# A change to a kernel

A Trainium2 kernel in raw Bass. Each change is traced through the code before it is run; then its result is given, and at the end why.

## The inputs

From the reference program:

~~~python
D_MODEL = 1024
BATCH = 1
SEQ = 512
DEPTH = 2
GRID_W = 64
CTX_LEN = 256
EPS = 1e-6
N_MOD = 6
HY_WIDTH = 512
HY_ORDER = 2
HY_BANDS = 16
HY_EMB = 1 + 2 * HY_BANDS
HY_FFN = 64
SHORT_K = 3
HY_FAST_DECAY = 0.3
HY_SLOW_DECAY = 1.5
HY_TARGET = 1e-2
MLA_HEADS = 8
QK_NOPE = 64
QK_ROPE = 32
V_DIM = 64
Q_LORA = 384
KV_LORA = 256
ROPE_PAIRS = QK_ROPE // 4
ROPE_BASE = 10000.0
ATTN_SCALE = (QK_NOPE + QK_ROPE) ** -0.5
Q_BLOCK = 128
N_GROUPS = 8
EXP_PER_GROUP = 8
N_EXPERTS = N_GROUPS * EXP_PER_GROUP
TOP_K = 2
D_EXPERT = 256
MOE_BLOCK = 128
HY_COLS = (HY_ORDER + 1) * HY_WIDTH
MLA_END = HY_COLS + Q_LORA + KV_LORA + QK_ROPE
IN_COLS = MLA_END + 2 * D_MODEL
kernel_name = "hyena_mla_hier_moe_dit_trunk"
~~~

The reference program's inputs, by name, type and shape:

~~~text
x: float32 [1, 512, 1024]
c: float32 [1, 1024]
ctx: float32 [1, 256, 1024]
c_ctx: float32 [1024]
w_ada: float32 [2, 1024, 6144]
b_ada: float32 [2, 6144]
norm1_g: float32 [2, 1024]
w_in: float32 [2, 1024, 4256]
q_norm_g: float32 [2, 384]
kv_norm_g: float32 [2, 256]
w_uq: float32 [2, 384, 768]
w_ukv: float32 [2, 256, 1024]
sc_w: float32 [2, 3, 1536]
sc_b: float32 [2, 1536]
flt_w1: float32 [2, 33, 64]
flt_b1: float32 [2, 64]
flt_freq: float32 [2, 64]
flt_w2: float32 [2, 64, 64]
flt_b2: float32 [2, 64]
flt_w3: float32 [2, 64, 2048]
flt_bias: float32 [2, 2, 512]
w_hy_o: float32 [2, 512, 1024]
w_mla_o: float32 [2, 512, 1024]
w_out: float32 [2, 1024, 1024]
norm2_g: float32 [2, 1024]
w_router_g: float32 [2, 1024, 8]
b_router_g: float32 [2, 8]
w_router_e: float32 [2, 1024, 64]
b_router_e: float32 [2, 64]
w_gate_e: float32 [2, 64, 1024, 256]
w_up_e: float32 [2, 64, 1024, 256]
w_down_e: float32 [2, 64, 256, 1024]
final_g: float32 [1024]
~~~

## The kernel

This version passes the check below. Parts that the changes do not touch are left out, as marked.

~~~python
import itertools
import math
from contextlib import ExitStack, contextmanager
import concourse.bass as bass
from concourse import mybir
import numpy as np
F32 = mybir.dt.float32
I32 = mybir.dt.int32
ACT = mybir.ActivationFunctionType
ALU = mybir.AluOpType
AX = mybir.AxisListType
P = 128
D = 1024
KC = D // P
SEQ, CTX = 512, 256
TOK = SEQ + CTX
XT, CT = SEQ // P, CTX // P
TT = TOK // P
DEPTH = 2
EPS = 1e-6
N_MOD = 6
GRID_W = 64
HW = 512
HC = HW // P
# ... lines 25 to 30 left out
QC, KVC = QL // P, KVL // P
# ... lines 32 to 38 left out
NE = NG * EG
DE = 256
SLOTS = 64
# ... lines 42 to 105 left out
def stage(nc, name, signals, buffers=()):
    with ExitStack() as ctx:
        mine = {n: ctx.enter_context(nc.sbuf_tensor(f"{name}_{n}", shape, dt[0] if dt else F32))
                for n, shape, *dt in buffers}
        sems = {n: nc.alloc_semaphore(f"{name}_{n}") for n in signals}
# ... lines 111 to 113 left out
        with nc.Block() as block:
            yield block, {**mine, **sems}
        ended_signals.extend(sems.values())
class Chain:
    def __init__(self, eng, sem, start=0):
        self.eng, self.sem, self.n = eng, sem, start
    def __call__(self, ins):
        self.n = self.n + 1
        ins.then_inc(self.sem, 1)
        self.eng.wait_ge(self.sem, self.n)
def refined_rsqrt(nc, link, root, var, tmp):
    link(nc.vector.reciprocal(root, root))
    link(nc.vector.tensor_tensor(tmp, root, root, ALU.mult))
    link(nc.vector.scalar_tensor_tensor(tmp, tmp, -0.5, var, ALU.mult, ALU.mult))
    link(nc.vector.scalar_tensor_tensor(root, tmp, 1.5, root, ALU.add, ALU.mult))
# ... lines 129 to 135 left out
ADA_RING, ADA_COLS = 4, 512
def of_layer(l):
    return slice(l * FFN, (l + 1) * FFN)
def ada_load(sp, a, w, loaded, g):
    l, blk = divmod(g, N_MOD * D // ADA_COLS)
    src = a["w_ada"].rearrange("l (c p) n -> l p c n", p=P)[l, :, :, blk * ADA_COLS:(blk + 1) * ADA_COLS]
    sp.dma_start(w[:, g % ADA_RING], src).then_inc(loaded[g % ADA_RING], 16)
def prepare_stage(nc, m, a, consts, dram, rows_l, rows_g):
    RING, COLS = ADA_RING, ADA_COLS
    per = COLS // P
    BLOCKS = N_MOD * D // COLS
    sets = [(l, t) for l in range(DEPTH) for t, _, _ in spans(l < DEPTH - 1)]
    items = [(i, l, t, o) for i, (l, t) in enumerate(sets) for o in range(2)]
    NI = len(items)
    NF = 2 * HC
    first_ada = [RING]
    for _, _, t, _ in items:
        first_ada.append(first_ada[-1] + (4 if t else 3))
    assert first_ada[NI] == DEPTH * BLOCKS
    lengths = [(SEQ, CTX)[t] for _, _, t, _ in items]
    tiles = [n // P for n in lengths]
# ... lines 157 to 162 stand in the diff
        if k + 1 < NI:
            shared += [("taps", k + 1, g) for g in range(NF)]
    place = {what: n for n, what in enumerate(shared)}
# ... lines 166 to 181 stand in the diff
        def bank(n):
            return 2 + n % 2
        def ada_wait(eng, g):
            if g >= 0:
                eng.wait_ge(s["mod_done"], g + 1)
        @block.sync
        def _(sp):
            def decay(t):
                sp.dma_start(s[f"decay{t}"][:], consts[f"decay_{'xc'[t]}"].rearrange("(q p) n -> p q n", p=P)).then_inc(s[f"decay{t}_in"], 16)
            def dft(t):
                src = consts["dft_c"].rearrange("e (j p) k -> p e j k", p=P) if t else consts["taps_dft"].rearrange("e p k -> p e k")
                sp.dma_start(s[f"dft{t}"][:], src).then_inc(s[f"dft{t}_in"], 16)
# ... lines 194 to 205 left out
            for g in range(RING, DEPTH * BLOCKS):
                sp.wait_ge(s["rows_done"], g - RING + 1)
# ... lines 208 to 211 left out
            for t in range(TT):
                src = a["x"][0, t * P:(t + 1) * P] if t < XT else a["ctx"][0, (t - XT) * P:(t - XT + 1) * P]
                sp.dma_start(m.resid[:, t], src).then_inc(m.tokens_in, 16)
        @block.tensor
        def _(pe):
            def ada(g):
                pe.wait_ge(loaded[g % RING], 16 * (g // RING + 1))
# ... lines 219 to 224 left out
                last.then_inc(s["rows_done"], 1)
# ... lines 226 to 339 left out
        def _(act):
            def squares(k):
                for g in range(NF):
                    e, q = divmod(g, HC)
                    act.wait_ge(s["f_done"], NF * k + g + 1)
                    if NF * k + g >= 2:
                        act.wait_ge(s["sq_done"], NF * k + g - 1)
                    nc.scalar.activation(s["sq"][:, g % 2, 0:lengths[k]], taps_of[:, k % 2, e, q, 0:lengths[k]], ACT.Square,
                                         accum_out=ss[:, k % 2, g:g + 1]).then_inc(s["sq_done"], 1)
            def root(k):
                act.wait_ge(s["var_done"], k + 1)
                nc.scalar.activation(rn[:, k % 2], s["var"][:], ACT.Sqrt).then_inc(s["root_done"], 1)
            def backward(k):
                act.wait_ge(s["inverse_done"], k + 1)
                for q in range(HC):
                    b = taps_of[:, k % 2, 1, q, 0:lengths[k]]
                    nc.scalar.mul(b, b, rn[:, k % 2, HC + q:HC + q + 1]).then_inc(s["t_done"], 1)
            def turned_out(k):
# ... lines 358 to 360 left out
                for g in range(0, 2 * tiles[k], 2):
                    part, j = divmod(g, tiles[k])
                    act.wait_ge(s["tr_done"], turned[k] + g + 1)
                    nc.scalar.activation(f[:, part, j], m.ps[:, bank(place["turn", k, g])], ACT.Copy).then_inc(s["tr_evac_a"], 1)
            def other(k, j, part):
# ... lines 366 to 370 left out
                if unit >= 1:
                    act.wait_ge(s[folded], unit)
                nc.scalar.activation(s["other"][:, part], m.ps[:, 6 + part], ACT.Copy).then_inc(s["other_done"], 1)
            def evacuate(g):
                act.wait_ge(s["rows_done"], g + 1)
# ... lines 376 to 381 stand in the diff
            for at, n, src in rows_l:
                act.dma_start(s["table"][at:at + n, 0:DEPTH], src).then_inc(s["rows_in"], 16)
            act.dma_start(m.ones[:], consts["ones"]).then_inc(s["rows_in"], 16)
            act.wait_ge(s["c_turned"], 1)
            act.wait_ge(s["sil_zeroed"], 1)
# ... lines 387 to 390 left out
            for l in range(DEPTH):
                last = nc.scalar.activation(m.cols[:, l, 0:R_ALL], m.ps[:, 2, l * P:l * P + R_ALL], ACT.Copy)
# ... lines 393 to 399 left out
            root(0)
# ... lines 401 to 403 left out
            for k in range(NI):
# ... lines 405 to 407 left out
                if k + 1 < NI:
                    squares(k + 1)
                    root(k + 1)
                    evacuate(g + 1)
                    backward(k + 1)
                    other(k, 0, 0)
                else:
                    other(k, 0, 0)
                    other(k, 0, 1)
# ... lines 417 to 423 stand in the diff
                    other(k, 1, 0)
                    other(k, 1, 1)
                elif k + 1 < NI:
                    evacuate(g + 2)
                    other(k, 0, 1)
                    evacuate(g + 3)
        @block.gpsimd
        def _(pool):
            for unit, (k, j) in enumerate(units):
                i, l, t, o = items[k]
                ready = unit + 1 if t else first_unit[k] + 2
# ... lines 435 to 442 stand in the diff
            def decayed(k):
                i, l, t, o = items[k]
                if k >= 2:
                    dve.wait_ge(s["tr_done"], turned[k - 1])
                if t:
                    dve.wait_ge(s["decay1_in"], 16)
                for g in range(NF):
                    e, q = divmod(g, HC)
                    dve.wait_ge(s["h3_done"], NF * k + g + 1)
                    nc.vector.tensor_tensor(taps_of[:, k % 2, e, q, 0:lengths[k]], m.ps[:, bank(place["taps", k, g]), 0:lengths[k]],
                                            s[f"decay{t}"][:, q], ALU.mult).then_inc(s["f_done"], 1)
            def inverse_norm(k):
                r = rn[:, k % 2]
                dve.wait_ge(s["sq_done"], NF * (k + 1))
                nc.vector.memset(taps_of[:, k % 2, 1, :, 0:1], 0.0)
                nc.vector.tensor_scalar_add(s["var"][:], ss[:, k % 2], EPS).then_inc(s["var_done"], 1)
                dve.wait_ge(s["root_done"], k + 1)
                refined_rsqrt(nc, link, r, s["var"][:], s["tmp"][:])
                dve.sem_inc(s["inverse_done"], 1)
            def combine(k):
                g, n = taps_of[:, k % 2], lengths[k]
                for q in range(HC):
                    dve.wait_ge(s["t_done"], HC * k + q + 1)
                    last = nc.vector.scalar_tensor_tensor(g[:, 0, q, 0:n], g[:, 0, q, 0:n], rn[:, k % 2, q:q + 1], g[:, 1, q, 0:n], ALU.mult, ALU.add)
# ... lines 467 to 473 left out
            def turned_out(k):
# ... lines 475 to 477 left out
                for g in range(1, 2 * tiles[k], 2):
                    part, j = divmod(g, tiles[k])
                    dve.wait_ge(s["tr_done"], turned[k] + g + 1)
                    nc.vector.tensor_copy(f[:, part, j], m.ps[:, bank(place["turn", k, g])]).then_inc(s["tr_evac_v"], 1)
            def fold(k, j, part):
# ... lines 483 to 485 left out
                if items[k][2] == 0:
                    even = taps_of[:, k % 2, 0, 2 * part:2 * part + 2]
                    if j == 0:
                        dve.wait_ge(s["other_done"], copies[unit] - 1 + part)
                        nc.vector.tensor_tensor(even[:, 0], m.ps[:, 4 + part], s["other"][:, part], ALU.add)
                        nc.vector.tensor_tensor(even[:, 1], m.ps[:, 4 + part], s["other"][:, part], ALU.subtract).then_inc(s[folded], 1)
                        return
                    for p in range(2):
                        if part == 0 and unit >= 3:
                            dve.wait_ge(h_out[p], 16 * (unit // 2))
# ... lines 496 to 506 left out
                if unit >= 2:
                    dve.wait_ge(h_out[unit % 2], 16 * (unit // 2))
                dve.wait_ge(s["other_done"], copies[unit] - 1 + part)
                nc.vector.tensor_tensor(out[:, unit % 2, 0, part], m.ps[:, 4 + part], s["other"][:, part], ALU.add)
                nc.vector.tensor_tensor(out[:, unit % 2, 1, part], m.ps[:, 4 + part], s["other"][:, part],
                                        ALU.subtract).then_inc(s[folded], 1)
            def columns(g):
                l, blk = divmod(g, BLOCKS)
                dve.wait_ge(s["cols_done"], g + 1)
                nc.vector.tensor_reduce(m.mod[:, l, :, blk * per:(blk + 1) * per].rearrange("p s j -> p j s"),
                                        m.ps[:, g % 2].rearrange("p (j q r) -> p j r q", q=4, r=32)[:, :, 0:2], AX.X, ALU.add).then_inc(s["mod_done"], 1)
            def biases(l):
                dve.wait_ge(s["mod_done"], (l + 1) * BLOCKS)
                for t in range(2):
                    last = nc.vector.tensor_tensor(m.mod[:, l, t], m.mod[:, l, t], m.cols[:, l, R_ADA:R_ADA + N_MOD * KC], ALU.add)
                link(last)
                for t in range(2):
# ... lines 524 to 529 stand in the diff
            for k in range(2):
                dve.wait_ge(s["mlp_done"], k + 1)
                link(nc.vector.tensor_scalar(x, m.ps[:, 4 + 2 * k:6 + 2 * k].rearrange("p b n -> p (b n)")[:, 0:TOK],
                                             s["vec"][:, 2 * k:2 * k + 1], s["vec"][:, 1:2], ALU.add, ALU.mult))
                link(nc.vector.tensor_scalar(kk, x, 1.0 / TWO_PI, ROUND, ALU.mult, ALU.add))
# ... lines 535 to 548 left out
            for k in range(NI):
# ... lines 550 to 552 left out
                if k + 1 < NI:
# ... lines 554 to 558 left out
                    columns(g + 1)
                else:
                    fold(k, 0, 0)
                    fold(k, 0, 1)
                    columns(g)
# ... lines 564 to 569 stand in the diff
                if k + 1 < NI and tiles[k] // 2 > 1:
                    fold(k, 0, 1)
                    split(k + 1)
                    fold(k, 1, 0)
                    fold(k, 1, 1)
                elif k + 1 < NI:
                    split(k + 1)
                    fold(k, 0, 1)
                    columns(g + 2)
            biases(1)
def mod_row(dram, l, t, part):
    return dram["mod"][l, t, part].partition_broadcast(P)
def gain_row(dram, l, t, k):
# ... lines 583 to 667 stand in the diff
def blend(nc, m, l, a, dram, s, homes, streams, out):
    work = [(t, at // P + j) for t, at, n in streams for j in range(n // P)]
    NT = len(work)
    final = out is not None
    y, g, spread, ss, var, tmp, r = (homes[name] for name in ("y", "g", "spread", "ss", "var", "tmp", "r"))
    gated, scaled, sq = homes["gated"], homes["scaled"], homes["sq"]
# ... lines 674 to 680 left out
        for t, _, _ in streams:
# ... lines 682 to 684 left out
    def sync(sp):
        sp.wait_ge(s["late_done"], 1)
        for j, (t, tile) in enumerate(work):
            for k in range(2):
                at = k * TOK + tile * P
                sp.dma_start(y[j][:, k], dram["y"][at:at + P]).then_inc(s[f"y{j}_in"], 16)
# ... lines 691 to 695 left out
    def gpsimd(pool):
        for j, (t, tile) in enumerate(work):
            for k in range(2):
                nc.gpsimd.tensor_scalar(spread[:, j, k], m.ident[:], m.weight[:, k, tile:tile + 1], None, ALU.mult).then_inc(s["weights_spread"], 1)
    def tensor(pe):
        def sums(j):
            pe.wait_ge(s["weights_spread"], 2 * j + 2)
            pe.wait_ge(s[f"y{j}_in"], 32)
# ... lines 704 to 723 left out
    def scalar(act):
        def square(j):
            act.wait_ge(s["added"], j + 1)
            if j >= 1:
                act.wait_ge(s["sq_done"], j)
            nc.scalar.activation(sq[:], m.resid[:, work[j][1]], ACT.Square, accum_out=ss[:, j:j + 1]).then_inc(s["sq_done"], 1)
        def root(j):
            act.wait_ge(s["chain"], 5 * j + 1)
            nc.scalar.activation(r[:, j:j + 1], var[:, j:j + 1], ACT.Sqrt).then_inc(s["root_done"], 1)
        def scale(j):
            act.wait_ge(s["chain"], 5 * j + 5)
            if j >= 2:
                act.wait_ge(s["tr_done"], j - 1)
            nc.scalar.mul(scaled[:, j % 2], m.resid[:, work[j][1]], r[:, j:j + 1]).then_inc(s["scaled"], 1)
        def keep(j):
            t, tile = work[j]
            act.wait_ge(s["tr_done"], j + 1)
            for c in range(ACT_CHUNKS):
                last = nc.scalar.activation(homes["u"][:, c, tile * P:(tile + 1) * P], m.ps[:, 4 + 2 * (j % 2) + c // 4, (c % 4) * P:(c % 4 + 1) * P],
                                            ACT.Identity, scale=m.gain[:, l + 1, t, 0, c:c + 1], bias=m.mod[:, l + 1, t, c:c + 1])
            last.then_inc(s["evac_a"], 1)
# ... lines 745 to 754 left out
    def vector(dve):
        link = Chain(dve, s["chain"])
# ... lines 757 to 768 left out
        def add(j):
            dve.wait_ge(s["gain_done"], j + 1)
            resid = m.resid[:, work[j][1]]
            nc.vector.tensor_tensor(resid, resid, gated[:, j % 2], ALU.add).then_inc(s["added"], 1)
        def keep(j):
            t, tile = work[j]
            dve.wait_ge(s["tr_done"], j + 1)
            for c in range(ACT_CHUNKS, KC):
                last = nc.vector.tensor_scalar(homes["u"][:, c, tile * P:(tile + 1) * P], m.ps[:, 4 + 2 * (j % 2) + c // 4, (c % 4) * P:(c % 4 + 1) * P],
                                               m.gain[:, l + 1, t, 0, c:c + 1], m.mod[:, l + 1, t, c:c + 1], ALU.mult, ALU.add)
            last.then_inc(s["evac_v"], 1)
# ... lines 780 to 798 left out
    w, loaded = early
# ... lines 800 to 802 left out
def hyena_in_stage(nc, m, l, w_in, streams, early, then):
    n_tok = sum(n for _, _, n in streams)
    tiles = n_tok // P
    NT = 3 * HC
# ... lines 807 to 809 left out
    w, loaded = early
    u11, u12, u21, u22 = (m.u[:, k * KH:(k + 1) * KH, n * H:(n + 1) * H] for k in range(2) for n in range(2))
    with stage(nc, f"hyin{l}", ["t1_done", "t2_done", "t3_done", "t4_done", "s1_done", "s2_done", "s3_done", "s4_done",
# ... lines 813 to 830 left out
        def _(sp):
            sp.wait_ge(s["p4_done"], 2)
            hyena_in_loads(w_in, l, early, 2)(sp)
            then(sp)
        @block.gpsimd
        def _(pool):
            for i in range(NP):
                a11, a12, a21, a22 = weights(i)
                weights_in(pool, i)
                before(pool, "p5_done", i)
                nc.gpsimd.tensor_tensor(s1, a21, a22, ALU.add).then_inc(s["s1_done"], 1)
                pool.wait_ge(s["s1_done"], i + 1)
                before(pool, "p6_done", i)
                nc.gpsimd.tensor_tensor(s2, s1, a11, ALU.subtract).then_inc(s["s2_done"], 1)
                pool.wait_ge(s["s2_done"], i + 1)
                before(pool, "p3_done", i)
                nc.gpsimd.tensor_tensor(s4, a12, s2, ALU.subtract).then_inc(s["s4_done"], 1)
                nc.gpsimd.tensor_tensor(a21, a11, a21, ALU.subtract).then_inc(s["s3_done"], 1)
# ... lines 849 to 897 left out
        def _(act):
            def turned_out(k):
                act.wait_ge(s["tr_done"], k + 1)
                dst = m.v if k < HC else m.x1
                for half in range(2):
                    a, b = 4 * half, min(4 * half + 4, tiles)
                    if a < b:
                        ins = nc.scalar.activation(dst[:, a:b, (k % HC) * P:(k % HC + 1) * P],
                                                   m.ps[:, 4 + half, 0:(b - a) * P].rearrange("p (j c) -> p j c", c=P),
                                                   ACT.Copy)
                        ins.then_inc(s["tr_evac"], 1 if tiles > 4 else 2)
            def middle(k):
                dst = s["conv"][:, k % 2] if k < 2 * HC else m.x2[:, k - 2 * HC]
                if 2 <= k < 2 * HC:
                    act.wait_ge(s["tr_done"], k - 1)
                nc.scalar.activation(dst[:, 0:n_tok], s["c"][:, (k // 2) % 2, k % 2], ACT.Identity,
                                     scale=col(R_SCW + NT, k), bias=col(R_SCB, k)).then_inc(s["mid_done"], 1)
            for i in range(NP):
                act.wait_ge(s["p1_done"], i + 1)
                before(act, "c21_done", i)
                nc.scalar.activation(s["p1"][:], m.ps[:, B1, 0:H], ACT.Copy).then_inc(s["p1_kept"], 1)
                if i >= 1:
                    middle(2 * i - 1)
                if 1 <= i <= HC:
                    turned_out(2 * i - 2)
# ... lines 923 to 981 left out
    buf, loaded = early[name]
# ... lines 983 to 987 left out
def latent_units(l):
# ... lines 989 to 995 left out
    units = [(i, *part) for step in steps for of in step for i, part in of]
# ... lines 997 to 1000 left out
    w, loaded = latent["w"], latent["in"]
    cols = slice(QL, QL + KVL) if k else slice(0, QL)
    sp.dma_start(w[:, :, cols], w_in[l].rearrange("(c p) n -> p c n", p=P)[:, :, Q0:KR0][:, :, cols]).then_inc(loaded[k], 16)
def conv_stage(nc, m, l, streams, consts, dram, early, w_in, latent):
# ... lines 1005 to 1009 left out
    sems = ["dft1_in", "idft0_in", "idft1_in", "h1_in", "fwd_done", "other_done", "z_done", "z_joined", "products_done", "u_done", "sine_done", "dve", "y_done", "inv_done", "evac",
# ... lines 1011 to 1013 left out
    units, ahead_of, behind = latent_units(l)
    own = [name for t, _, _ in streams for name in (f"dft{t}", f"h{t}", f"idft{t}") if name not in early]
    bufs = [(name, conv_shape(name)) for name in own]
# ... lines 1017 to 1019 left out
    with stage(nc, f"conv{l}", sems, bufs) as (block, s):
        data = {**early, **{name: (s[name], s[f"{name}_in"]) for name in own}}
        @block.sync
        def _(sp):
            latent_loads(sp, l, w_in, latent, 1)
            for name in own:
                conv_load(sp, data, name, l, 0, consts, dram)
            latent_loads(sp, l, w_in, latent, 0)
            sp.dma_start(s["wkr"][:, :, 0:ROPE], w_in[l].rearrange("(c p) n -> p c n", p=P)[:, :, KR0:G0]).then_inc(s["wkr_in"], 16)
            for t, _, _ in streams:
                sp.wait_ge(s["products_done"], order0[t, 1] + 1)
                sp.wait_ge(s["u_done"], order0[t, 1] + 1)
                conv_load(sp, data, f"h{t}", l, 1, consts, dram)
# ... lines 1033 to 1118 left out
        def _(act):
# ... lines 1120 to 1128 left out
            def other(i):
                J = jobs[i][2] // P // 2
# ... lines 1131 to 1141 left out
        def _(pool):
            pool.wait_ge(s["wkr_in"], 16)
            raw = s["wkr"][:, :, 0:ROPE].rearrange("p c (a h k) -> p c a h k", a=2, h=2)
            swap = s["wkr"][:, :, ROPE:2 * ROPE].rearrange("p c (a h k) -> p c a h k", a=2, h=2)
            for h in range(2):
                for a in range(2):
                    nc.gpsimd.tensor_copy(swap[:, :, a, h], raw[:, :, a, 1 - h]).then_inc(s["swapped"], 1)
            for k, i in enumerate(pooled):
                pool.wait_ge(s["u_done"], i + 1)
                u = s["u"][:, :, 0:jobs[i][2] // P // 2]
                nc.gpsimd.tensor_tensor(u[:, :, :, 0], u[:, :, :, 0], u[:, :, :, 1], ALU.add).then_inc(s["sine_done"], 1)
        @block.vector
        def _(dve):
            link = Chain(dve, s["dve"])
            def unfold(i):
                t, at, n, o, half = jobs[i]
                J = n // P // 2
# ... lines 1159 to 1162 left out
                first, other, y = m.ps[:, 0:2 * J:2], s["other"][:, 0:J], s["y"][:, i % 2, :, 0:J]
# ... lines 1164 to 1171 left out
            def products(i):
                t, at, n, o, half = jobs[i]
                J = n // P // 2
                w, u, y = s["t"][:, :, 0:J], s["u"][:, :, 0:J], s["y"][:, i % 2, :, 0:J]
                transfer, loaded = data[f"h{t}"]
# ... lines 1177 to 1193 left out
            def sums(i):
                t, at, n, o, half = jobs[i]
                J = n // P // 2
# ... lines 1197 to 1248 left out
def qkv_stage(nc, m, l, w_in, w_ukv, consts, streams_q, latent, values, then):
# ... lines 1250 to 1254 left out
    with stage(nc, f"qkv{l}", ["rope_in", "turned", "sq_done",
                               "sum_done", "dve", "root_done", "diag_done", "rows_done", "norm_done", "key_zeroed"],
               [("sq", [P, QC + KVC, TOK]), ("r", [P, sum(tiles_of)]), ("var", [P, sum(tiles_of)]), ("tmp", [P, sum(tiles_of)]),
                ("diag", [P, sum(tiles_of), P]), ("t", [P, 2, SEQ]), ("g", [P, QC])]) as (block, s):
# ... lines 1259 to 1264 left out
        def _(sp):
            sp.dma_start(m.rope[:], consts["rope"]).then_inc(s["rope_in"], 16)
            for c in range(KVC):
                v_cols = w_ukv[l, c * P:(c + 1) * P].rearrange("p (h k) -> p h k", h=HEADS)[:, :, NOPE:NOPE + VD]
                sp.dma_start(wv[:, c], v_cols).then_inc(wv_in, 16)
            then(sp)
        @block.gpsimd
        def _(pool):
            nc.gpsimd.memset(m.key[NOPE:QK, :, 0:SEQ], 0.0).then_inc(s["key_zeroed"], 1)
        @block.tensor
        def _(pe):
            def sums(k):
                first, past = ((0, QC), (QC, QC + KVC))[k]
# ... lines 1278 to 1280 left out
                        last = nc.tensor.matmul(m.ps[:, 4 + k, j:j + 1], s["sq"][:, c, j * P:(j + 1) * P], m.ones[:, 0:1],
                                                start=c == first, stop=c == past - 1)
# ... lines 1283 to 1287 left out
                        last = nc.tensor.matmul(m.ps[:, (4, 6)[k] + j // 4, (j % 4) * P:(j % 4 + 1) * P], m.ones[:], s["diag"][:, n],
                                                start=True, stop=True)
# ... lines 1290 to 1295 left out
        def _(act):
            nc.scalar.mul(s["g"][:], m.cols[:, l, R_QG:R_QG + QC], SCALE)
            def root(turn, k):
                act.wait_ge(s["dve"], 5 * turn + 1)
                part = slice(k * NQ, k * NQ + tiles_of[k])
                nc.scalar.activation(s["r"][:, part], s["var"][:, part], ACT.Sqrt).then_inc(s["root_done"], 1)
            for i in order:
                n = sum(n for _, _, n in streams(i))
                nc.scalar.activation(s["sq"][:, i, 0:n], raw_of(i)[:, 0:n], ACT.Square).then_inc(s["sq_done"], 1)
            root(0, 1)
            root(1, 0)
# ... lines 1307 to 1312 left out
                link(nc.vector.tensor_scalar(s["var"][:, part], m.ps[:, 4 + k, 0:tiles_of[k]], 1.0 / (QL, KVL)[k], EPS, ALU.mult, ALU.add))
# ... lines 1314 to 1317 left out
                        nc.vector.tensor_scalar_mul(s["diag"][:, n], m.ident[:], s["r"][:, k * NQ + j:k * NQ + j + 1]).then_inc(s["diag_done"], 1)
# ... lines 1319 to 1339 left out
    wq, wk, loaded = early
# ... lines 1341 to 1346 left out
def attention_stage(nc, m, l, a, streams_q, early, values_w, then):
# ... lines 1348 to 1351 left out
    groups, units = [], []
    for i in range(NPAIR):
        for at, k0, nk in ((0, 0, TOK), (GQ, 0, TOK)) + (((SEQ, SEQ, CTX),) if ctx_q else ()):
# ... lines 1355 to 1367 left out
    wq, wk, loaded = early
    wv, wv_in = values_w
    first = (("v", 0), ("v", 1), ("p", 0), ("v", 2), ("p", 1), ("v", 3), ("p", 2), ("v", 4), ("p", 3), ("v", 5)) + ((("p", 4),) if ctx_q else ())
    with stage(nc, f"attn{l}", ["swapped", "key_copied", "v_done", "v_evac", "proj_done", "rot_done", "proj_act", "rotated",
# ... lines 1372 to 1384 left out
        def _(sp):
            for i in range(1, NPAIR):
                for h in range(2):
                    sp.wait_ge(s["proj_done"], NK * i)
                    attention_loads(sp, l, i, a, early)(h)
            then(sp)
# ... lines 1391 to 1424 left out
        def _(pe):
# ... lines 1426 to 1478 left out
            def values(g):
                i, at, k0, nk, past = groups[g]
# ... lines 1481 to 1512 left out
        def _(act):
            def keep(i, k):
                kind = kinds[k]
                act.wait_ge(s["proj_done"], NK * i + k + 1)
                par = i % 2
                if kind[:2] == "qx":
                    act.wait_ge(s["rot_done"], 2 * i + k + 1)
                    nc.scalar.activation(s["q"][0:QK, par, k, 0:SEQ], m.ps[0:QK, 7], ACT.Copy).then_inc(s["proj_act"], 1)
                elif kind == "qc":
                    for h in range(2):
                        last = nc.scalar.activation(s["q"][0:QK, par, h, SEQ:TOK], m.ps[0:QK, 7, h * CTX:(h + 1) * CTX], ACT.Copy)
                    last.then_inc(s["proj_act"], 1)
                else:
                    at, n_k = (0, SEQ) if kind == "kx" else (SEQ, CTX)
                    for h in range(2):
                        last = nc.scalar.activation(keys[par][0:NOPE, h, at:at + n_k], m.ps[h * NOPE:(h + 1) * NOPE, 7, 0:n_k], ACT.Copy)
                    last.then_inc(s["proj_act"], 1)
            def exponential(u):
# ... lines 1531 to 1534 left out
                nc.scalar.activation(s["p"][:, u % 4, 0:nk], scores_of(u), ACT.Exp, bias=s["nm"][:, u % 2:u % 2 + 1],
                                     accum_out=s["sum"][:, u % 4:u % 4 + 1]).then_inc(s["exp_done"], 1)
# ... lines 1537 to 1554 left out
        def _(dve):
# ... lines 1556 to 1582 left out
            def output(g):
                i, at, k0, nk, past = groups[g]
# ... lines 1585 to 1605 left out
    w, loaded = early
    for at, n, src, col in ((0, KC, a["w_in"], G0), (KC, KC, a["w_in"], G0 + D), (2 * KC, HC, a["w_hy_o"], 0),
                            (2 * KC + HC, HC, a["w_mla_o"], 0)):
# ... lines 1609 to 1613 left out
    w, loaded = early
# ... lines 1615 to 1630 left out
        def _(sp):
            for c in range(2, KC):
                sp.wait_ge(s["p4_done"], c - 1)
                sp.wait_ge(s["branches_done"], c - 1)
                merge_loads(sp, l, c // 2, c % 2, a, early)
            then(sp)
# ... lines 1637 to 1770 left out
    w, loaded = early
    for g in range(2):
        eng.dma_start(w[:, g], w_out[l].rearrange("(c p) n -> p c n", p=P)[:, :, g * 4 * P:(g + 1) * 4 * P]).then_inc(loaded[g], 16)
def out_stage(nc, m, l, dram, streams, early, picks, then):
    work = [(t, at // P + j) for t, at, n in streams for j in range(n // P)]
    NT = len(work)
    R = NG + NE
    w, loaded = early
    wr, lg = picks["wr"], picks["lg"]
    with stage(nc, f"out{l}", ["g_in", "mm_done", "prod_done", "added", "sq_done", "chain", "root_done", "gained", "utok_done", "tr_done", "ut_done",
# ... lines 1781 to 1785 left out
        def _(sp):
            sp.wait_ge(m.mod_rows, 16 * (DEPTH + 1))
            for t, _, _ in streams:
                for k, src in enumerate((mod_row(dram, l, t, 2), gain_row(dram, l, t, 1), mod_row(dram, l, t, 3))):
                    sp.dma_start(s["g"][:, t, k], src).then_inc(s["g_in"], 16)
            then(sp)
            for j, (t, tile) in enumerate(work):
                sp.wait_ge(s["utok_done"], j + 1)
                sp.dma_start(dram["u"][tile * P:(tile + 1) * P], s["utok"][:, j % 2]).then_inc(u_out[j % 2], 16)
            for k in range(2):
                sp.wait_ge(u_out[k], 16 * (NT // 2))
# ... lines 1797 to 1827 left out
        def _(act):
            for j, (t, tile) in enumerate(work):
                act.wait_ge(s["added"], j + 1)
                if j >= 1:
                    act.wait_ge(s["sq_done"], j)
                nc.scalar.activation(s["t"][:], m.resid[:, tile], ACT.Square, accum_out=s["ss"][:, j:j + 1]).then_inc(s["sq_done"], 1)
                act.wait_ge(s["chain"], 5 * j + 1)
                nc.scalar.activation(s["r"][:, j:j + 1], s["var"][:, j:j + 1], ACT.Sqrt).then_inc(s["root_done"], 1)
                act.wait_ge(s["tr_done"], j + 1)
                if j >= 1:
                    act.wait_ge(s["lg_done"], j)
                nc.scalar.activation(s["ut"][:], m.ps[:, 4:6].rearrange("p b (c q) -> p (b c) q", q=P), ACT.Copy).then_inc(s["ut_done"], 1)
        @block.vector
        def _(dve):
# ... lines 1842 to 1846 left out
            for j, (t, tile) in enumerate(work):
                r, var, tmp = (s[name][:, j:j + 1] for name in ("r", "var", "tmp"))
# ... lines 1849 to 1851 left out
                nc.vector.tensor_tensor(m.resid[:, tile], m.resid[:, tile], s["t"][:], ALU.add).then_inc(s["added"], 1)
                dve.wait_ge(s["sq_done"], j + 1)
                link(nc.vector.tensor_scalar(var, s["ss"][:, j:j + 1], 1.0 / D, EPS, ALU.mult, ALU.add))
                dve.wait_ge(s["root_done"], j + 1)
                refined_rsqrt(nc, link, r, var, tmp)
                u = s["utok"][:, j % 2]
                if j >= 2:
                    dve.wait_ge(u_out[j % 2], 16 * (j // 2))
                    dve.wait_ge(s["tr_done"], j - 1)
                nc.vector.scalar_tensor_tensor(u, m.resid[:, tile], r, s["g"][:, t, 1], ALU.mult, ALU.mult).then_inc(s["gained"], 1)
# ... lines 1862 to 1868 left out
def chip_memory(nc, ctx):
# ... lines 1870 to 1872 left out
    m.resid = sb("resid", [P, TT, D])
    m.tokens_in, m.mod_rows = nc.alloc_semaphore("tokens_in"), nc.alloc_semaphore("mod_rows")
    m.ident = sb("ident", [P, P])
    m.ones = sb("ones", [P, P])
    m.cols = sb("cols", [P, DEPTH, R_ALL])
# ... lines 1878 to 1883 stand in the diff
    return m
def mixers(nc, m, l, a, consts, dram, late, begun):
    last = l == DEPTH - 1
    streams = spans(not last)
    def buffer(scope, name, shape):
        return scope.enter_context(nc.sbuf_tensor(f"{name}{l}", shape, F32))
    def signals(name, n):
        return [nc.alloc_semaphore(f"{name}{l}_{k}") for k in range(n)]
    with ExitStack() as whole, ExitStack() as until_qkv, ExitStack() as until_conv:
# ... lines 1893 to 1896 left out
        w_hy = until_conv.enter_context(nc.sbuf_tensor(f"w_hy{l}", [P, 2, KC, HW], F32, side="right"))
# ... lines 1898 to 1904 left out
        with ExitStack() as part:
            m.v = buffer(part, "v", [P, TT, HW])
            m.x1 = buffer(part, "x1", [P, TT, HW])
            m.x2 = buffer(part, "x2", [P, HC, TOK])
            conv_early = {name: (buffer(part, name, conv_shape(name)), signals(f"{name}_in", 1)[0]) for name in ("dft0", "h0")}
# ... lines 1910 to 1960 left out
    loaded = picks["router_in"]
# ... lines 1962 to 1967 left out
def router_stage(nc, m, l, streams, picks, then):
    n_tok = sum(n for _, _, n in streams)
    NT = n_tok // P
# ... lines 1971 to 1974 left out
    sems = ["dve",
            "exps", "hot_done", "rank_done", "slots_done", "table_done"]
    bufs = [
# ... lines 1978 to 1984 left out
        def _(pe):
            pe.wait_ge(s["hot_done"], 1)
            nc.tensor.matmul(m.ps[:, 6, 0:NT * NE], triu[:], s["both"][:].rearrange("p t e -> p (t e)"), start=True, stop=False)
            nc.tensor.matmul(m.ps[:, 6, 0:NT * NE], m.ones[:], s["before"][:, 0:NT].rearrange("p t e -> p (t e)"), start=False, stop=True)
            last = nc.tensor.matmul(m.ps[:, 7, 0:NE], m.ones[:], s["before"][:, NT], start=True, stop=True)
            last.then_inc(s["rank_done"], 1)
            pe.wait_ge(s["slots_done"], 1)
            for k in range(2):
                for j in range(NT):
                    last = nc.tensor.matmul(m.ps[0:SLOTS, 0, 0:NE], s["slot"][:, k, j], s["tag"][:, k, j],
                                            start=k == 0 and j == 0, stop=k == 1 and j == NT - 1)
            last.then_inc(s["table_done"], 1)
        @block.scalar
        def _(act):
            act.wait_ge(s["exps"], 1)
            nc.scalar.activation(s["e"][:], s["e"][:], ACT.Exp).then_inc(s["exps"], 1)
            act.wait_ge(s["exps"], 3)
            nc.scalar.activation(s["ex"][:], s["ex"][:], ACT.Exp).then_inc(s["exps"], 1)
# ... lines 2003 to 2042 left out
            link(nc.vector.tensor_tensor(s["before"][:, 1], s["before"][:, 0], s["both"][:, 0], ALU.add))
            for j in range(1, NT):
                last = nc.vector.tensor_tensor(s["before"][:, j + 1], s["before"][:, j], s["both"][:, j], ALU.add)
# ... lines 2046 to 2098 left out
        last = nc.tensor.transpose(ps[:, c * SLOTS:(c + 1) * SLOTS], src.rearrange("p (q c) -> p c q", c=n)[:, c], ident[0:SLOTS, 0:SLOTS])
# ... lines 2100 to 2108 left out
def moe_stage(nc, m, l, a, dram, ring, homes, streams, picks, out):
# ... lines 2110 to 2112 left out
    NT = n_tok // P
    NOV = overflow_blocks(n_tok)
    sel, pos, cnt, iota = picks["sel"], picks["pos"], picks["cnt"], picks["iota"]
    sems = ["g0", "g1", "g2", "s0", "s1", "zeroed", "gu_done", "xt_done", "ht_done", "down_done",
            "silu_done", "x_evac", "ya", "h_done", "ht_evac", "yb", "turns", "dve", "late_slots", "late_table", *LATE_SIGNALS, *BLEND_SIGNALS]
    bufs = [("slot", [P, 2, NT, SLOTS]), ("tag", [P, 2, NT, NOV]), ("late_base", [P, NE]), ("incl", [P, NE]),
# ... lines 2119 to 2133 left out
        def rounds(eng, body, after_first=None):
# ... lines 2135 to 2146 left out
        def _(sp):
            def next_gate_up(j, b):
                wait(sp, s["gu_done"], j - (RU - 1))
                load_gate_up(sp, a, l, j, slots[b], gu_in[b])
            def next_down(j, b):
                wait(sp, s["down_done"], j - (RU - 1))
                load_down(sp, a, l, j, slots[b], down_in[b])
            next_gate_up(RU, 0)
            with sp.Fori(1, NE // RU) as i:
                for b in range(1, RU + 1):
                    next_gate_up(i * RU + b, b % RU)
                    next_down(i * RU + b - 1, b - 1)
            for j in range(NE // RU * RU + 1, NE):
                next_gate_up(j, j % RU)
                next_down(j - 1, (j - 1) % RU)
            next_down(NE - 1, (NE - 1) % RU)
            joined.early_loads(sp)
            late.sync(sp)
            joined.sync(sp)
# ... lines 2166 to 2287 left out
                link(nc.vector.scalar_tensor_tensor(s["at"][:], s["q"][:], -float(SLOTS), pos[:, :, 0:NT], ALU.mult, ALU.add))
# ... lines 2289 to 2322 left out
def late_experts(nc, m, l, a, dram, s, ring, n_tok):
    NOV = overflow_blocks(n_tok)
# ... lines 2325 to 2399 left out
def blend_homes(nc, l, slot_at, base, top, final):
# ... lines 2401 to 2412 left out
    else:
        homes["u"], homes["w_hy"] = at("next_u", [P, KC, TOK], base), at("next_w_hy", [P, 2, KC, HW], top - 2 * KC * HW * 4)
        homes["w_hy_in"] = [nc.alloc_semaphore(f"w_hy_in{l + 1}_{k}") for k in range(2)]
    return homes
def experts(nc, m, l, a, consts, dram, late, out_early, out):
    streams = spans(l < DEPTH - 1)
# ... lines 2419 to 2454 left out
def trunk(nc, a, consts, out):
    ended_signals.clear()
    with ExitStack() as ctx:
        m = chip_memory(nc, ctx)
        dram = {"u": nc.dram_tensor("rows_in", [TOK, D], F32).ap(), "y": nc.dram_tensor("rows_out", [A_ALL, D], F32).ap(),
                "mod": nc.dram_tensor("mod_rows", [DEPTH, 2, N_MOD, D], F32).ap(), "gain": nc.dram_tensor("gain_rows", [DEPTH, 2, 2, D], F32).ap(),
                "h": [[nc.dram_tensor(f"transfer{l}_{t}", [2, P, 2, (SEQ, CTX)[t] // P // 2, 2, HW], F32).ap() for t in range(2)]
# ... lines 2462 to 2488 left out
~~~

## The check

Each version is built for the chip and then run in the instruction-level simulator with its race detector on. The run must end, and the outputs must be finite and agree with the reference within bounds. A version can fail by a data race, a semaphore race, a deadlock, NaN or inf, wrong values, a read of memory that it has not written, or a refusal by the build. The simulator fills memory that was never written with NaN and refuses most reads of bytes that still belong to an earlier tile.

## Change 1, to the kernel above

~~~diff
--- before.py
+++ after.py
@@ -157,6 +157,7 @@
     turned = [2 * sum(tiles[:k]) for k in range(NI + 1)]
     units = [(k, j) for k in range(NI) for j in range(tiles[k] // 2)]
     first_unit = [sum(tiles[:k]) // 2 for k in range(NI + 1)]
+    m.transfers = len(units) // 2
     shared = [("taps", 0, g) for g in range(NF)]
     for k in range(NI):
         shared += [("turn", k, g) for g in range(2 * tiles[k])]
@@ -166,16 +167,16 @@
     sems = ["c_in", "rows_in", "small_in", "w3_in", "decay0_in", "decay1_in", "dft0_in", "dft1_in", "sil_zeroed", "c_turned", "rows_turned", "cols_kept", "sil_done",
             *(f"ada{k}_in" for k in range(ADA_RING)), "mlp_done", "sines", "dve", "h3_done", "f_done", "sq_done", "var_done", "root_done", "inverse_done", "combined",
             "t_done", "taps_done", "tr_done", "tr_evac_a", "tr_evac_v", "cos_done", "sin_done", "cos_folded", "sin_folded",
-            "other_done", "h0_out", "h1_out", "rows_done", "rows_evac", "cols_done", "mod_done"]
+            "other_done", "rows_done", "rows_evac", "cols_done", "mod_done", "tok_sq_done", "tok_var_done", "tok_root_done"]
     bufs = [("w", [P, ADA_RING, KC, ADA_COLS]), ("feat0", [EMB, SEQ]), ("feat1", [EMB, CTX]), ("w1", [EMB, DEPTH, FFN]), ("w2", [P, FFN]),
             ("w3", [P, 4 * HW]), ("vec", [P, 3]), ("sil", [P, KC, 32]), ("table", [P, DEPTH + 1, P]),
             ("dft0", [P, len(TAPS_WAVES), P]), ("dft1", [P, 4, CT // 2, CTX // 2]),
             ("decay0", [P, HC, SEQ]), ("decay1", [P, HC, CTX]),
             ("h", [P, TOK]), ("rows", [P, 2, COLS]),
             ("g", [P, 2, 2, HC, SEQ]), ("f", [P, 2, XT, HW]), ("sq", [P, 2, SEQ]), ("ss", [P, 2, NF]), ("var", [P, NF]), ("tmp", [P, NF]),
-            ("rn", [P, 2, NF]), ("out", [P, 2, 2, 2, HW]), ("other", [P, 2, HW])]
+            ("rn", [P, 2, NF]), ("out", [P, 2, 2, 2, HW]), ("other", [P, 2, HW]), ("tok_ss", [P, TT]), ("tok_tmp", [P, TT])]
     with stage(nc, "prep", sems, bufs) as (block, s):
-        loaded, h_out = [s[f"ada{k}_in"] for k in range(RING)], [s["h0_out"], s["h1_out"]]
+        loaded, h_out = [s[f"ada{k}_in"] for k in range(RING)], m.transfers_out
         taps_of, f, out, ss, rn = s["g"], s["f"], s["out"], s["ss"], s["rn"]
         angle, turns = (out[:, i].rearrange("p a b n -> p (a b n)")[:, 0:TOK] for i in range(2))
         copies = list(itertools.accumulate(0 if items[k][2] == 0 and j == 1 else 2 for k, j in units))
@@ -376,6 +377,14 @@
                 if g >= 2:
                     act.wait_ge(s["cols_done"], g - 1)
                 nc.scalar.activation(s["rows"][:, g % 2], m.ps[:, g % 2], ACT.Copy).then_inc(s["rows_evac"], 1)
+            def token_squares():
+                act.wait_ge(m.tokens_in, 16 * TT)
+                act.wait_ge(s["sq_done"], NF * NI)
+                for j in range(TT):
+                    if j:
+                        act.wait_ge(s["tok_sq_done"], j)
+                    nc.scalar.activation(s["sq"][:].rearrange("p b n -> p (b n)"), m.resid[:, j], ACT.Square,
+                                         accum_out=s["tok_ss"][:, j:j + 1]).then_inc(s["tok_sq_done"], 1)
             for at, n, src in rows_g:
                 act.dma_start(s["table"][at:at + n, DEPTH], src).then_inc(s["c_in"], 16)
             act.dma_start(m.ident[:], consts["ident"]).then_inc(s["c_in"], 16)
@@ -417,7 +426,10 @@
                     evacuate(g + 1)
                     other(k, 1, 0)
                     other(k, 1, 1)
+                    token_squares()
                     evacuate(g + 2)
+                    act.wait_ge(s["tok_var_done"], 1)
+                    nc.scalar.activation(m.first_r, m.first_var, ACT.Sqrt).then_inc(s["tok_root_done"], 1)
                 if k + 1 < NI and tiles[k] // 2 > 1:
                     other(k, 0, 1)
                     evacuate(g + 2)
@@ -435,8 +447,6 @@
                 pool.wait_ge(s["cos_folded"], ready)
                 pool.wait_ge(s["sin_folded"], ready)
                 pool.dma_start(dram["h"][l][t][o, :, :, j], out[:, unit % 2]).then_inc(h_out[unit % 2], 16)
-            for r in range(2):
-                pool.wait_ge(h_out[r], 16 * (len(units) // 2))
         @block.vector
         def _(dve):
             link = Chain(dve, s["dve"])
@@ -524,6 +534,11 @@
                     for k, (part, row) in enumerate(((1, R_G1), (4, R_G2))):
                         nc.vector.scalar_tensor_tensor(m.gain[:, l, t, k], m.mod[:, l, t, part * KC:(part + 1) * KC],
                                                        1.0, m.cols[:, l, row:row + KC], ALU.add, ALU.mult)
+            def token_roots():
+                dve.wait_ge(s["tok_sq_done"], TT)
+                nc.vector.tensor_scalar(m.first_var, s["tok_ss"][:], 1.0 / D, EPS, ALU.mult, ALU.add).then_inc(s["tok_var_done"], 1)
+                dve.wait_ge(s["tok_root_done"], 1)
+                refined_rsqrt(nc, link, m.first_r, m.first_var, s["tok_tmp"][:])
             nc.vector.memset(s["sil"][:], 0.0).then_inc(s["sil_zeroed"], 1)
             dve.wait_ge(s["small_in"], 16 * 7)
             x, kk = angle, turns
@@ -564,6 +579,7 @@
                     fold(k, 1, 0)
                     fold(k, 1, 1)
                     columns(g + 1)
+                    token_roots()
                     columns(g + 2)
                 if g - 1 < BLOCKS <= first_ada[k + 1] - 1:
                     biases(0)
@@ -583,85 +599,60 @@
     return dram["gain"][l, t, k].partition_broadcast(P)
 def first_norm_stage(nc, m, dram, prefetch):
     streams = spans(True)
-    work = [(t, at // P + j) for t, at, n in streams for j in range(n // P)]
-    NT = len(work)
-    sems = ["sq_done", "chain", "root_done", "diag_done", "tr_done", "evac_a", "evac_v", "mod_turned", "mod_kept"]
-    bufs = [("ss", [P, NT]), ("var", [P, NT]), ("tmp", [P, NT]), ("r", [P, NT]), ("sq", [P, D]), ("diag", [P, 2, P]),
-            ("mod", [2 * N_MOD * KC, 3, P])]
-    ended = {sum(n for _, _, n in streams[:k + 1]) // P: streams[k] for k in range(len(streams))}
+    sems = ["diag_done", "tr_done", "evac_a", "evac_v", "mod_turned", "mod_kept"]
+    bufs = [("diag", [P, TT, P]), ("mod", [2 * N_MOD * KC, 3, P])]
     with stage(nc, "norm1", sems, bufs) as (block, s):
+        def evacuated(eng, past):
+            eng.wait_ge(s["evac_a"], (past + 1) // 2)
+            if past // 2:
+                eng.wait_ge(s["evac_v"], past // 2)
         @block.sync
         def _(sp):
+            for r in range(2):
+                sp.wait_ge(m.transfers_out[r], 16 * m.transfers)
+            prefetch(sp)
             sp.wait_ge(s["mod_kept"], 1)
             for l in range(DEPTH):
                 sp.dma_start(dram["mod"][l].rearrange("t m (c p) -> (t m c) p", p=P), s["mod"][:, l]).then_inc(m.mod_rows, 16)
             sp.dma_start(dram["gain"].rearrange("l t k (c p) -> (l t k c) p", p=P), s["mod"][0:4 * DEPTH * KC, 2]).then_inc(m.mod_rows, 16)
-            prefetch(sp)
+        @block.tensor
+        def _(pe):
+            for k, (t, at, n) in enumerate(streams):
+                first = at // P
+                for c in range(KC):
+                    if k:
+                        evacuated(pe, c + 1)
+                    for j in range(n // P):
+                        if c == 0:
+                            pe.wait_ge(s["diag_done"], first + j + 1)
+                        last = nc.tensor.matmul(m.ps[:, c, j * P:(j + 1) * P], m.resid[:, first + j, c * P:(c + 1) * P], s["diag"][:, first + j],
+                                                start=True, stop=True)
+                    last.then_inc(s["tr_done"], 1)
+            evacuated(pe, KC + 1)
+            for l in range(DEPTH):
+                nc.tensor.transpose(m.ps[0:2 * N_MOD * KC, 0, l * P:(l + 1) * P], m.mod[:, l].rearrange("p t n -> p (t n)"), m.ident[:])
+            nc.tensor.transpose(m.ps[0:4 * DEPTH * KC, 0, 2 * P:3 * P], m.gain.rearrange("p l t k c -> p (l t k c)"),
+                                m.ident[:]).then_inc(s["mod_turned"], 1)
         @block.scalar
         def _(act):
-            def square(j):
-                t, tile = work[j]
-                act.wait_ge(m.tokens_in, 16 * TT)
-                if j >= 1:
-                    act.wait_ge(s["sq_done"], j)
-                nc.scalar.activation(s["sq"][:], m.resid[:, tile], ACT.Square, accum_out=s["ss"][:, j:j + 1]).then_inc(s["sq_done"], 1)
-            def root(j):
-                act.wait_ge(s["chain"], 5 * j + 1)
-                nc.scalar.activation(s["r"][:, j:j + 1], s["var"][:, j:j + 1], ACT.Sqrt).then_inc(s["root_done"], 1)
-            def keep(t, at, n, past):
+            for k, (t, at, n) in enumerate(streams):
                 for c in range(0, KC, 2):
-                    act.wait_ge(s["tr_done"], past)
+                    act.wait_ge(s["tr_done"], k * KC + c + 1)
                     nc.scalar.activation(m.u[:, c, at:at + n], m.ps[:, c, 0:n], ACT.Identity, scale=m.gain[:, 0, t, 0, c:c + 1],
                                          bias=m.mod[:, 0, t, c:c + 1]).then_inc(s["evac_a"], 1)
             act.wait_ge(s["mod_turned"], 1)
             for k, n in ((0, 2 * N_MOD * KC), (1, 2 * N_MOD * KC), (2, 4 * DEPTH * KC)):
-                last = nc.scalar.activation(s["mod"][0:n, k], m.ps[0:n, 7, k * P:(k + 1) * P], ACT.Copy)
+                last = nc.scalar.activation(s["mod"][0:n, k], m.ps[0:n, 0, k * P:(k + 1) * P], ACT.Copy)
             last.then_inc(s["mod_kept"], 1)
-            for j in range(NT + 2):
-                if 1 <= j <= NT:
-                    square(j - 1)
-                if j >= 2:
-                    root(j - 2)
-                if j >= 2 and j - 1 in ended:
-                    keep(*ended[j - 1], j - 1)
-        @block.tensor
-        def _(pe):
-            for l in range(DEPTH):
-                nc.tensor.transpose(m.ps[0:2 * N_MOD * KC, 7, l * P:(l + 1) * P], m.mod[:, l].rearrange("p t n -> p (t n)"), m.ident[:])
-            nc.tensor.transpose(m.ps[0:4 * DEPTH * KC, 7, 2 * P:3 * P], m.gain.rearrange("p l t k c -> p (l t k c)"),
-                                m.ident[:]).then_inc(s["mod_turned"], 1)
-            pe.wait_ge(s["mod_kept"], 1)
-            for j, (t, tile) in enumerate(work):
-                at = streams[t][1] // P
-                pe.wait_ge(s["diag_done"], j + 1)
-                if t and tile == at:
-                    pe.wait_ge(s["evac_a"], KC // 2)
-                    pe.wait_ge(s["evac_v"], KC // 2)
-                for c in range(KC):
-                    last = nc.tensor.matmul(m.ps[:, c, (tile - at) * P:(tile - at + 1) * P], m.resid[:, tile, c * P:(c + 1) * P], s["diag"][:, j % 2],
-                                            start=True, stop=True)
-                last.then_inc(s["tr_done"], 1)
         @block.vector
         def _(dve):
-            link = Chain(dve, s["chain"])
-            def scale(j):
-                r, var, tmp = (s[name][:, j:j + 1] for name in ("r", "var", "tmp"))
-                dve.wait_ge(s["sq_done"], j + 1)
-                link(nc.vector.tensor_scalar(var, s["ss"][:, j:j + 1], 1.0 / D, EPS, ALU.mult, ALU.add))
-                dve.wait_ge(s["root_done"], j + 1)
-                refined_rsqrt(nc, link, r, var, tmp)
-                if j >= 2:
-                    dve.wait_ge(s["tr_done"], j - 1)
-                nc.vector.tensor_scalar_mul(s["diag"][:, j % 2], m.ident[:], r).then_inc(s["diag_done"], 1)
-            def keep(t, at, n, past):
+            for j in range(TT):
+                nc.vector.tensor_scalar_mul(s["diag"][:, j], m.ident[:], m.first_r[:, j:j + 1]).then_inc(s["diag_done"], 1)
+            for k, (t, at, n) in enumerate(streams):
                 for c in range(1, KC, 2):
-                    dve.wait_ge(s["tr_done"], past)
+                    dve.wait_ge(s["tr_done"], k * KC + c + 1)
                     nc.vector.tensor_scalar(m.u[:, c, at:at + n], m.ps[:, c, 0:n], m.gain[:, 0, t, 0, c:c + 1], m.mod[:, 0, t, c:c + 1],
                                             ALU.mult, ALU.add).then_inc(s["evac_v"], 1)
-            for j in range(2, NT + 2):
-                scale(j - 2)
-                if j - 1 in ended:
-                    keep(*ended[j - 1], j - 1)
 BLEND_SIGNALS = ["g_in", *(f"y{j}_in" for j in range(TT)), "weights_spread", "sum_done", "gain_done", "added", "sq_done", "chain", "root_done", "scaled",
                  "tr_done", "evac_a", "evac_v", "out_done", "out_stored"]
 ACT_CHUNKS = 4
@@ -1878,6 +1869,8 @@
     m.mod = sb("mod", [P, DEPTH, 2, N_MOD * KC])
     m.gain = sb("gain", [P, DEPTH, 2, 2, KC])
     m.weight = sb("weight", [P, 2, TT])
+    m.first_r, m.first_var = m.weight[:, 0], m.weight[:, 1]
+    m.transfers_out = [nc.alloc_semaphore(f"transfer{k}_out") for k in range(2)]
     m.table = sb("table", [P, NE + overflow_blocks(TOK)], I32)
     m.over = sb("over", [P, 1 + overflow_blocks(TOK)], I32)
     m.ps = ctx.enter_context(nc.psum_tensor("ps", [P, 8, 512], F32))
~~~

### Trace

1. The diff, hunk by hunk.
 - `m.transfers = len(units) // 2` is a Python number.
 - Prep semaphores lose `h0_out`/`h1_out` and gain `tok_sq_done`, `tok_var_done`, `tok_root_done`. Prep buffers gain `tok_ss` and `tok_tmp`, [P, 6] each. `h_out` becomes `m.transfers_out`.
 - Scalar gains `token_squares` (writes all of `sq`, and `tok_ss`) and one Sqrt into `m.first_r`.
 - Pool loses its final wait on the transfers.
 - Vector gains `token_roots` between `columns(g + 1)` and `columns(g + 2)` of the last item.
 - `first_norm_stage` is rewritten. `diag` has six slots, matmuls run bank by bank, the mod/gain transposes move from bank 7 to bank 0 at the end, and sync waits for the transfers and prefetches first.
 - `chip_memory` gains `first_r`/`first_var` as views of `m.weight`, plus two semaphores.

2. Transfer counts. The sets are (0,x), (0,c), (1,x), so there are six items with tiles 4,4,2,2,4,4. The units are 2+2+1+1+2+2 = 10, five per parity. Sync waits 16*5 = 80 on each semaphore, equal to the five `then_inc(h_out[unit % 2], 16)`. The printed ring waits, `16 * (unit // 2)`, keep their values. `transfers_out` comes from `chip_memory` and is not in a stage's `sems`, so `ended_signals` never receives it. The counts agree.

3. Can `sq` be overwritten too early? [P, 2, 512] flattens to 1024 = D elements, matching `m.resid[:, j]`. `act.wait_ge(s["sq_done"], NF * NI)` waits for 48, and `squares` produces 8 for each of k = 0..5, the last issued at k = 4. Each later token square waits `tok_sq_done >= j`, so writes to the same buffer are ordered. `tok_ss[:, j]` is written by `accum_out` for j = 0..5, and Vector reads it after `tok_sq_done >= 6`. Closed.

4. Who wrote `resid`? `act.wait_ge(m.tokens_in, 16 * TT)` waits for 96, from six DMAs. Sync issues these after its ada loop, whose last wait is `rows_done >= 23 - 4 + 1 = 20`. `first_ada` is 4,7,10,14,18,21,24, so at k = 5 g is 21. Scalar reaches `token_squares` after `evacuate(22)`, which waits `rows_done >= 23`. PE has passed 20 by then without needing anything from the token code. Lines 208 to 211 are left out, but nothing printed makes them depend on a token signal.

5. Can Scalar and Vector wait on each other in the last item? Scalar: `evacuate(22)`, `other(5,1,0)`, `other(5,1,1)`, squares, `evacuate(23)`, wait `tok_var_done`, Sqrt. Vector: `fold(5,1,0)`, `fold(5,1,1)`, `columns(22)`, wait for six squares, variance, wait `tok_root_done`, refinement, `columns(23)`.
 - Both folds precede Vector's new wait, so Scalar's `other` calls are not starved.
 - `columns(22)` needs `cols_done` 23, which follows from `evacuate(22)`, issued before the squares.
 - `evacuate(23)` needs `rows_done` 24 and `cols_done >= 22`. PE's `ada(23)` reuses bank 1, last read by `columns(21)`, which Vector finished earlier. Its own lines 219 to 224 are left out; a ring of two banks needs no more than `mod_done` 22, and Vector has given 23.
 - The variance needs only squares that Scalar has already issued.
 The printed order contains no cycle.

6. Variance and root ordering. Vector writes `first_var` and increments `tok_var_done`. Scalar waits for it, writes `first_r` and increments `tok_root_done`, and Vector waits for that. So Vector's own later read of `first_var` is ordered through Scalar. The Trainium skill, on VectorE, warns that a same-engine read after write needs a semaphore. The four refinement steps each pass through `link`, which waits on each increment. `Chain` keeps its own count, so four extra links before `biases(1)` shift nothing there. The formula is unchanged: 1/D, EPS, Sqrt, then reciprocal and one correction.

7. Views of `m.weight`. It is [P, 2, 6], so `[:, 0]` and `[:, 1]` are disjoint [P, 6] views. The printed readers of weights are in `blend`, long after norm1. The per-partition scalar `m.first_r[:, j:j + 1]` is [P, 1] in SBUF, legal for VectorE.

8. Norm1 matmuls, stream x. Vector writes six distinct `diag` slots, so no reuse wait is needed. PE at c = 0 waits `diag_done` 1,2,3,4 and writes bank 0 in columns 0:512. c = 1..7 fill banks 1..7, each ending with one `tr_done`. Scalar's c = 0 waits for 1, c = 2 for 3, c = 6 for 7. Vector's c = 1 waits for 2, c = 7 for 8. The skill's TensorE page states that matmuls complete in program order, so an increment on the last covers the earlier ones. No bank is read while PE writes it.

9. Stream ctx, first = 4. `evacuated(pe, c + 1)`:
 - c = 0: `evac_a >= 1`; bank 0 was Scalar's first copy.
 - c = 1: `evac_a >= 1`, `evac_v >= 1`; bank 1 was Vector's first.
 - c = 4: `evac_a >= 3` covers banks 0,2,4.
 - c = 7: both >= 4; bank 7 was Vector's fourth.
 Diag waits are 5 and 6. Readers wait 8 + c + 1, from 9 to 16. Is the tile index still right? `tok_ss` column j belongs to `m.resid[:, j]`, and the matmul pairs `resid[:, first + j]` with `diag[:, first + j]`. The values match the old ones.

10. Transposes into bank 0. `evacuated(pe, KC + 1)` gives past = 9: `evac_a >= 5`, `evac_v >= 4`. The fifth Scalar copy is ctx c = 0, bank 0's last reader. Outputs are 96, 96 and 64 partitions in columns 0:384, inside one bank. Scalar copies after `mod_turned`, past its own eight evacuations. Sync then stores after `mod_kept`. The three stores still give `mod_rows` 48, as `out_stage` waits. Sync's wait for the transfers cannot block, since those DMAs are already issued.

11. Lost `tokens_in` wait in norm1. PE now reads `resid` with no wait of its own except on diag. Scalar took the wait in prep, and the block change stands between; the old norm1 likewise had PE read `m.mod` and `m.gain` straight after prep, so that boundary must order all engines.

12. Transfers past the end of prep. The last DMAs read `out`, and Pool's final wait for them is gone. Does norm1 write those bytes? Prep's buffers before `out` are w 65536, feat0 2048, feat1 1024, w1 512, w2 256, w3 8192, sil 1024, table 1536, dft1 2048, decays 12288, h 3072, rows 4096, g 32768, f 16384 and sq 4096, about 155,000 bytes plus dft0. So `out` lies at least some 151 KiB past the stack base, near the top. `w_hy` (32768 bytes, `side="right"`) can overlap it, and its load is `prefetch(sp)`, issued after both waits for 80. `m.u` is 24576 bytes and norm1's own buffers are 4608 bytes. `blend_homes` puts the next `u` at `base` and the next `w_hy` at `top`, which suggests the same layout for layer 0. Lines 1893 to 1904, which place `m.u`, are left out. On the printed evidence these writes fall on old `w` bytes, not on `out`.

13. Readers of `dram["h"]`. `conv_load` for these runs on sync after norm1, or across later blocks, and sync waited for all ten transfers. The removed Pool wait is replaced for them.

14. Space and signals. Prep grows by 48 bytes before padding, norm1 shrinks. Semaphores rise by three while prep is open. Neither total can be formed from the printed lines, and both growths are small.

15. Weighing. No count, bank or index disagrees. The riskiest access is the reuse of `out`'s bytes at the top of SBUF by new writes, closed by `sp.wait_ge(m.transfers_out[r], 16 * m.transfers)` ahead of `prefetch(sp)`. The residual doubt is the unprinted placement of `m.u` and the norm1 buffers. The forecast is that the version passes.

Verdict before the run: it passes the check (chance of passing: 85 in 100).

### Result

The version failed with a data race.

~~~text
RaceCondition: Single-core race (core 0)
WRITE(v0) without proper synchronization with prior op READ(norm1_mod) that updates mod_rows to 48, but this WRITE only waited on mod_rows >= 0. The prior op is SDMA packets on HWDGE queue of SP (qSPDynamicHW) engines 0,1,2,3,4,5,6,7,8,9,10,11,12,13,14,15 (#46 on engine 0).
Prior Instruction I-1843 :  SP DMACopy out=[dt.float32@gain_rows_set:[[128, 64], [1, 128]]] in=[dt.float32@norm1_mod_set+256:[[384, 64], [1, 128]]] queue=qSPDynamicHW mode=Copy oob_is_err=True cce_op=AluOpType.bypass single_packet=False ant_dge_precooked=False  update:S[mod_rows]+=16
Current Instruction I-2388 : ACT Activation wait:S[hyin0_tr_done]>=1 out=[dt.float32@v0_set:[[3072, 128], [512, 4], [1, 128]]] in=[dt.float32@ps_set+2048:[[4096, 128], [1, 512]], 0, 1, 0] func=ActivationFunctionType.Copy  update:S[hyin0_tr_evac]++1
~~~

## Trying a fix

The message sets ACT's write of `v0`, which waited on `hyin0_tr_done`, against the SP store still reading `norm1_mod`; that store raises `mod_rows` to 48, and the write is ordered behind no count of it. The printed wait for 48 comes only in `out_stage`. Formerly `prefetch(sp)` followed the three stores. On each SP ring a later packet's write comes after an earlier packet's read, so the weight waits before hyin0's first results likely covered the stores. Change 1 put `prefetch(sp)` ahead of them, so its completion proves nothing about their reads. A repair must finish those reads before the stage frees `mod`. Waiting for 48 in `norm1` does so and keeps the early prefetch; restoring the old order would undo it. No other printed norm1 buffer is read by a DMA.

~~~diff
--- before.py
+++ after.py
@@ -616,4 +616,5 @@
                 sp.dma_start(dram["mod"][l].rearrange("t m (c p) -> (t m c) p", p=P), s["mod"][:, l]).then_inc(m.mod_rows, 16)
             sp.dma_start(dram["gain"].rearrange("l t k (c p) -> (l t k c) p", p=P), s["mod"][0:4 * DEPTH * KC, 2]).then_inc(m.mod_rows, 16)
+            sp.wait_ge(m.mod_rows, 16 * (DEPTH + 1))
         @block.tensor
         def _(pe):
~~~

The three stores add 16 each, so the wait for 48 is exact and all are issued before it; it cannot deadlock. The block's end then orders every later write to the bytes of `mod` behind their reads, and the later wait in `out_stage` stays satisfied. No buffer or semaphore is added. What remains is a second overlap hidden by this one, such as a transfer's read of `out` against unprinted placements, though sync already waits for those transfers. Chance of passing: 90 in 100.

The patched version passed the check.

The pass confirms that completing the three stores inside `norm1` removes the race; the patched version was not run on a chip. It shows no second fault behind the first. The patch cures the fault and keeps the early prefetch, but gives up the overlap of the stores with the start of hyin0. A wait in hyin0, ahead of the first write to the freed bytes, would keep more of it, so the try's "must finish those reads before the stage frees `mod`" is too strict: the reads need only finish before those bytes are written again. The earlier cover by the weight waits rests on left-out lines, as "likely" says.

## Why change 1 failed

The deciding rule rests on the DMA page of the Trainium skill: before an engine overwrites what an SP DMA reads, it needs that DMA's completion semaphore, or a later one on its queue that covers it. Before the change the weight loads likely supplied that cover for the stores' reads. The stores' outer dims of 96 and 64 and a 128-partition load all divide over 16 engines, so the ring order likely held on each.

The hazard on a chip is real, since a late store would send `v` data to `gain_rows`. Much work lies between, so a corrupt run is improbable (not run).

The trace in hindsight. Step 10 went wrong. It wrote "Sync then stores after `mod_kept`" and checked only that `mod_rows` still reaches 48 for `out_stage`. Who frees `s["mod"]`, and which wait covers the stores' reads, was never asked. The printed diff raises the question: `prefetch(sp)` changes sides, and `mod` is a buffer of `stage(nc, "norm1", ...)`.

Step 12 applied this very question to the prep transfers and treated the early `prefetch(sp)` only as something to guard. Step 15 then named the wait ahead of it as what closes the riskiest access, though the new order is what exposed the stores.

Step 11 closed on the argument that the old norm1 relied on the same block boundary. A boundary that orders engines does not complete an SP DMA unless one of them has waited for it, or for a later one on its queue that covers it, and the patched version adds a wait for the stores themselves. The counts in steps 2, 8 and 9 and the sum in step 12 recount correctly.

To carry over. When a change reorders DMAs on one queue, check every store that reads a stage's own buffer and has no completion wait before the stage ends. A later load on that queue, waited for by the next stage, may have been its only ordering.
